# A change to a kernel

A Trainium2 kernel in Tile. Each change is traced through the code before it is run; then its result is given, and at the end why.

## The reference

~~~python
import numpy as np
def setup_inputs():
    batch, seq, dim = 32, 512, 1024
    return {
        "x": np.random.randn(batch, seq, dim).astype(np.float32),
    }
def reference(x: np.ndarray) -> np.ndarray:
    return np.sum(x, axis=-1).astype(np.float32)
import numpy as _np_drawn
_drawn = setup_inputs
def setup_inputs():
    _np_drawn.random.seed(184264718)
    return _drawn()
~~~

## The kernel

This version passes the check below.

~~~python
from contextlib import ExitStack
import concourse.bass as bass
import concourse.tile as tile
from concourse import mybir
from concourse._compat import with_exitstack
def issue_first_load_at_entry(nc):
    main, *rest = nc.main_func.blocks
    SP = mybir.EngineType.SP
    for block in rest:
        insts = list(block.instructions)
        at = next(
            (k for k, i in enumerate(insts) if isinstance(i, mybir.InstDMACopy) and i.engine == SP),
            None,
        )
        if at is None:
            continue
        load = insts.pop(at)
        assert not load.sync_info.on_wait
        block.instructions = insts
        entry = list(main.instructions)
        k = next(k for k, i in enumerate(entry) if isinstance(i, mybir.InstDrain) and i.engine == SP)
        main.instructions = entry[:k] + [load] + entry[k:]
        return
@with_exitstack
def kernel_body(
    ctx: ExitStack,
    tc: tile.TileContext,
    x: bass.AP,
    out: bass.AP,
):
    nc = tc.nc
    nc.at_finalize(issue_first_load_at_entry)
    tc.close()
    tc.compile()
    fp32 = mybir.dt.float32
    P = 128
    batch, seq, dim = x.shape
    rows = batch * seq
    J = rows // P
    BIG = 16
    x_r = x.flatten_outer_dims()
    out_r = out.rearrange("b s -> (b s)")
    ONE = BIG
    TWO = J - ONE
    def region(first, n):
        lo, hi = first * P, (first + n) * P
        return (
            x_r[lo:hi, :].rearrange("(p j) d -> p j d", j=n),
            out_r[lo:hi].rearrange("(p j) -> p j", j=n),
        )
    x_a, out_a = region(0, ONE)
    x_b, out_b = region(ONE, TWO)
    def rows_from(j, n):
        if j < ONE:
            return x_a[:, j : j + n, :]
        return x_b[:, j - ONE : j - ONE + n, :]
    last = J // BIG - 1
    tail = last * BIG
    FIRST = 7
    c, width = 536, 488
    bufs = [
        ctx.enter_context(nc.sbuf_tensor(f"rows_{k}", [P, BIG * dim + 4], fp32))
        for k in range(3)
    ]
    sums = ctx.enter_context(nc.sbuf_tensor("sums", [P, J], fp32))
    unread = [
        ctx.enter_context(nc.psum_tensor(f"unread_{k}", [P, dim], fp32)) for k in range(4)
    ]
    def semaphore(name):
        return ctx.enter_context(nc.semaphore(name=name))
    def block_of(t, a, n):
        return t[:, a * dim : (a + n) * dim].rearrange("p (n d) -> p n d", d=dim)
    def load(dst, src, k):
        sem = semaphore(f"load_{k}")
        nc.sync.dma_start(out=dst, in_=src).then_inc(sem, 16)
        return sem
    summed = semaphore("summed")
    def vec(j, block):
        n = block.shape[1]
        return nc.vector.tensor_reduce(
            out=sums[:, j : j + n],
            in_=block,
            axis=mybir.AxisListType.X,
            op=mybir.AluOpType.add,
        )
    def halves(dst, src):
        n = src.shape[-1] // 2
        return nc.vector.tensor_tensor_reduce(
            out=src[:, :n],
            in0=src[:, :n],
            in1=src[:, n:],
            scale=1.0,
            scalar=0.0,
            op0=mybir.AluOpType.add,
            op1=mybir.AluOpType.add,
            accum_out=dst,
        )
    acts = semaphore("acts")
    n_acts = 0
    def act(j, src, landed=None):
        nonlocal n_acts
        if landed is not None:
            nc.scalar.wait_ge(landed, 16)
        if n_acts >= len(unread):
            nc.scalar.wait_ge(acts, n_acts - len(unread) + 1)
        nc.scalar.activation(
            out=unread[n_acts % len(unread)][:, :],
            in_=src,
            func=mybir.ActivationFunctionType.Copy,
            accum_out=sums[:, j : j + 1],
        ).then_inc(acts, 1)
        n_acts += 1
    t = bufs[0]
    block = block_of(t, 0, FIRST)
    landed = load(block, rows_from(tail, FIRST), "first")
    loads = [(landed, tail, block)]
    for g in range(last):
        t = bufs[(1 + g) % 3]
        if g > 0:
            nc.sync.wait_ge(summed, max(1, g - 1))
        block = block_of(t, 0, BIG)
        loads.append((load(block, rows_from(g * BIG, BIG), g), g * BIG, block))
    a = BIG - 1
    t = bufs[(1 + last) % 3]
    whole = t[:, a * dim + c : BIG * dim + 2]
    part = t[:, a * dim : a * dim + c]
    nc.vector.memset(whole[:, width + 1 :], 0.0)
    for landed, j, block in loads[:-1]:
        nc.vector.wait_ge(landed, 16)
        vec(j, block).then_inc(summed, 1)
    nc.sync.wait_ge(summed, last - 1)
    six = load(block_of(t, FIRST, 6), rows_from(tail + FIRST, 6), "six")
    two = load(block_of(t, FIRST + 6, 2), rows_from(tail + FIRST + 6, 2), "two")
    j = tail + a
    row = rows_from(j, 1)[:, 0, :]
    left = load(part, row[:, :c], "left")
    right = load(whole[:, 1 : width + 1], row[:, c:], "right")
    paired = semaphore("paired")
    pieces = (loads[-1] + (7,), (six, tail + FIRST, block_of(t, FIRST, 6), 2),
              (two, tail + FIRST + 6, block_of(t, FIRST + 6, 2), 1))
    for k, (landed, first, block, n_act) in enumerate(pieces):
        n = block.shape[1]
        nc.vector.wait_ge(landed, 16)
        for q in range(n - n_act):
            op = halves(sums[:, first + q : first + q + 1], block[:, q, :])
            if q == n - n_act - 1:
                op.then_inc(paired, 1)
        for q in range(n - n_act, n):
            act(first + q, block[:, q, :], landed if q == n - n_act else None)
    early = semaphore("early")
    nc.scalar.wait_ge(acts, 7)
    nc.scalar.wait_ge(paired, 1)
    nc.scalar.wait_ge(two, 16)
    nc.scalar.dma_start(out=out_b[:, : TWO - BIG], in_=sums[:, ONE : J - BIG]).then_inc(early, 16)
    nc.scalar.dma_start(out=out_a, in_=sums[:, :ONE]).then_inc(early, 16)
    nc.scalar.wait_ge(early, 32)
    carried = semaphore("carried")
    nc.vector.wait_ge(left, 16)
    halves(whole[:, :1], part).then_inc(carried, 1)
    nc.vector.wait_ge(right, 16)
    nc.vector.wait_ge(carried, 1)
    halves(sums[:, j : j + 1], whole).then_inc(paired, 1)
    stored = semaphore("stored")
    nc.sync.wait_ge(paired, len(pieces) + 1)
    nc.sync.wait_ge(acts, n_acts)
    nc.sync.dma_start(out=out_b[:, TWO - BIG :], in_=sums[:, J - BIG :]).then_inc(stored, 16)
    nc.sync.wait_ge(stored, 16)
_INS = ['x']
_OUTS = [((32, 512), 'float32')]
def kernel(**inputs):
    import numpy as _np
    import concourse.bacc as _bacc
    import concourse.tile as _tile
    from concourse import mybir as _mybir
    from concourse.bass_utils import run_bass_kernel_spmd as _run
    nc = _bacc.Bacc("TRN2", target_bir_lowering=False, num_devices=1)
    arrays, args = {}, []
    for name in _INS:
        a = _np.ascontiguousarray(inputs[name])
        if a.dtype.kind in "iu":
            a = a.astype(_np.int64)
        arrays[f"in_{name}_dram"] = a
        args.append(nc.dram_tensor(f"in_{name}_dram", a.shape, _mybir.dt.from_np(a.dtype), kind="ExternalInput").ap())
    for i, (shape, dtype) in enumerate(_OUTS):
        dt = _mybir.dt.from_np(_np.dtype(dtype))
        args.append(nc.dram_tensor(f"out_{i}_dram", shape, dt, kind="ExternalOutput").ap())
    with _tile.TileContext(nc) as tc:
        kernel_body(tc, *args)
    r = _run(nc, [arrays], core_ids=[0])
    got = tuple(r.results[0][f"out_{i}_dram"] for i in range(len(_OUTS)))
    return got[0]
~~~

## The check

Each version is built for the chip and then run in the instruction-level simulator with its race detector on. The run must end, and the outputs must be finite and agree with the reference within bounds. A version can fail by a data race, a semaphore race, a deadlock, NaN or inf, wrong values, a read of memory that it has not written, or a refusal by the build. The simulator fills memory that was never written with NaN and refuses most reads of bytes that still belong to an earlier tile. Tile gives a tile its slot at its first write; tiles of one tag take their slots in the order in which the code first writes them, while other ready work may be reordered; a deadlock over slots is found when the kernel is built.

## Change 1, to the kernel above

~~~diff
--- before.py
+++ after.py
@@ -56,8 +56,7 @@
         return x_b[:, j - ONE : j - ONE + n, :]
     last = J // BIG - 1
     tail = last * BIG
-    FIRST = 7
-    c, width = 536, 488
+    c, width = 464, 560
     bufs = [
         ctx.enter_context(nc.sbuf_tensor(f"rows_{k}", [P, BIG * dim + 4], fp32))
         for k in range(3)
@@ -110,35 +109,38 @@
             accum_out=sums[:, j : j + 1],
         ).then_inc(acts, 1)
         n_acts += 1
-    t = bufs[0]
-    block = block_of(t, 0, FIRST)
-    landed = load(block, rows_from(tail, FIRST), "first")
-    loads = [(landed, tail, block)]
+    loads = []
     for g in range(last):
-        t = bufs[(1 + g) % 3]
-        if g > 0:
-            nc.sync.wait_ge(summed, max(1, g - 1))
+        t = bufs[g % 3]
+        if g == 2:
+            nc.sync.wait_ge(loads[0][0], 16)
+        elif g > 2:
+            nc.sync.wait_ge(summed, g - 2)
         block = block_of(t, 0, BIG)
         loads.append((load(block, rows_from(g * BIG, BIG), g), g * BIG, block))
+    t = bufs[last % 3]
     a = BIG - 1
-    t = bufs[(1 + last) % 3]
+    j = tail + a
     whole = t[:, a * dim + c : BIG * dim + 2]
     part = t[:, a * dim : a * dim + c]
     nc.vector.memset(whole[:, width + 1 :], 0.0)
-    for landed, j, block in loads[:-1]:
+    nc.sync.wait_ge(summed, last - 2)
+    ten = load(block_of(t, 0, 10), rows_from(tail, 10), "ten")
+    four = load(block_of(t, 10, 4), rows_from(tail + 10, 4), "four")
+    line = rows_from(tail + 14, 2).rearrange("p n d -> p (n d)")
+    left = load(t[:, 14 * dim : a * dim + c], line[:, : dim + c], "left")
+    right = load(whole[:, 1 : width + 1], line[:, dim + c :], "right")
+    for landed, first, block in loads[:-1]:
         nc.vector.wait_ge(landed, 16)
-        vec(j, block).then_inc(summed, 1)
-    nc.sync.wait_ge(summed, last - 1)
-    six = load(block_of(t, FIRST, 6), rows_from(tail + FIRST, 6), "six")
-    two = load(block_of(t, FIRST + 6, 2), rows_from(tail + FIRST + 6, 2), "two")
-    j = tail + a
-    row = rows_from(j, 1)[:, 0, :]
-    left = load(part, row[:, :c], "left")
-    right = load(whole[:, 1 : width + 1], row[:, c:], "right")
+        vec(first, block).then_inc(summed, 1)
     paired = semaphore("paired")
-    pieces = (loads[-1] + (7,), (six, tail + FIRST, block_of(t, FIRST, 6), 2),
-              (two, tail + FIRST + 6, block_of(t, FIRST + 6, 2), 1))
-    for k, (landed, first, block, n_act) in enumerate(pieces):
+    landed, first, block = loads[-1]
+    nc.vector.wait_ge(landed, 16)
+    vec(first, block[:, :10, :]).then_inc(paired, 1)
+    for q in range(10, BIG):
+        act(first + q, block[:, q, :], landed if q == 10 else None)
+    pieces = ((ten, tail, block_of(t, 0, 10), 4), (four, tail + 10, block_of(t, 10, 4), 1))
+    for landed, first, block, n_act in pieces:
         n = block.shape[1]
         nc.vector.wait_ge(landed, 16)
         for q in range(n - n_act):
@@ -147,10 +149,11 @@
                 op.then_inc(paired, 1)
         for q in range(n - n_act, n):
             act(first + q, block[:, q, :], landed if q == n - n_act else None)
+    act(j - 1, block_of(t, 14, 1)[:, 0, :], left)
     early = semaphore("early")
-    nc.scalar.wait_ge(acts, 7)
+    nc.scalar.wait_ge(acts, 6)
     nc.scalar.wait_ge(paired, 1)
-    nc.scalar.wait_ge(two, 16)
+    nc.scalar.wait_ge(left, 16)
     nc.scalar.dma_start(out=out_b[:, : TWO - BIG], in_=sums[:, ONE : J - BIG]).then_inc(early, 16)
     nc.scalar.dma_start(out=out_a, in_=sums[:, :ONE]).then_inc(early, 16)
     nc.scalar.wait_ge(early, 32)
~~~

### Trace

1. The hunks in order.
- Hunk 1: `FIRST` goes and `c, width` become 464, 560. This moves the column split of the last row.
- Hunk 2a: the "first" load goes. The loop over g uses `bufs[g % 3]`, with a wait on `loads[0][0]` at g == 2 and on `summed, g - 2` above that.
- Hunk 2b: the tail goes to `bufs[last % 3]` behind `summed, last - 2`. Its loads are now `ten`, `four`, `left` and `right`, with `left` also carrying row 14.
- Hunk 2c: the last big block is split into a `vec` of 10 rows that increments `paired`, and 6 `act` calls. `pieces` becomes two entries.
- Hunk 3: there is an extra `act(j - 1, ..., left)`. The early stores wait for `acts` 6, `paired` 1 and `left` 16.

2. Shapes. rows = 16384, J = 128, ONE = 16, TWO = 112, last = 7, tail = 112, a = 15, j = 127.
- `whole` is columns 15824 to 16385, 562 wide. `part` is 15360 to 15823, 464 wide.
- The memset covers `whole[:, 561:]`, which is column 16385. The buffer has 16388 columns.
- `right` writes `whole[:, 1:561]`, columns 15825 to 16384, which is 560 elements. Its source `line[:, 1488:]` of 2048 is also 560.
- `left` writes columns 14336 to 15823, 1488 elements, from `line[:, :1488]`.
- `halves` splits 464 into 232 + 232 and 562 into 281 + 281. All are even and match.

3. Is `line` a legal view? `rows_from(126, 2)` is `x_b[:, 110:112, :]`. Its steps are 1024 and 1, so n and d merge. Partition stays in dim 0, as the Trainium skill's SBUF page requires of an operand.

4. Slots across the loop. g = 0, 1, 2 take buffers 0, 1, 2. g = 3 takes buffer 0 behind `summed` 1 (block 0 summed). g = 4 takes buffer 1 behind 2. g = 5 takes buffer 2 behind 3. g = 6 takes buffer 0 behind 4, so block 3 is summed. The g == 2 wait only throttles, since buffer 2 is fresh.

The tail takes buffer 1, last read by block 4. `nc.sync.wait_ge(summed, last - 2)` is 5, so blocks 0 to 4 are summed, which closes the reuse. The vector loop runs over `loads[:-1]` and raises `summed` to 6, so no wait on it lacks an increment.

5. Does the entry hoist still find a load with no wait? The first SP DMA is now load 0, issued before any `wait_ge` on sync. `assert not load.sync_info.on_wait` sees the same kind of instruction as before.

6. Rows against columns of `sums`.
- Blocks 0 to 5 give columns 0 to 95.
- Block 6 gives 96 to 105 by `vec` and 106 to 111 by six acts.
- `ten` gives 112 to 117 by halves and 118 to 121 by acts.
- `four` gives 122 to 124 by halves and 125 by act.
- `act(j - 1)` gives 126, and the last `halves` gives 127.
The loops now name their variable `first`, so j stays 127. Every column has exactly one writer.

7. PSUM and `acts`. Four tensors of 4 KiB per partition fill 8 banks, with one writer engine. Act number n waits for `acts` n - 3 before reusing its tensor. The total is 6 + 4 + 1 + 1 = 12 acts. Each source row is either read by an act or overwritten by a `halves`, never both. Landings are waited: row 126 is guarded by `left`, and the later rows of each piece follow the first act's wait on the same queue.

8. The early stores read `sums[:, 16:112]` and `sums[:, :16]`. `acts` 6 covers 106 to 111. `paired` 1 is reached by `vec(first, block[:, :10, :]).then_inc(paired, 1)`, covering 96 to 105. The vector reductions before it precede it on a queue the Trainium skill's PSUM page calls strict FIFO, and blocks 0 to 5 each raise `summed` earlier. These columns are complete. The stores read no column at or above 112, so the tail writers do not touch them.

9. The carried value. `halves(whole[:, :1], part)` waits `left` and raises `carried`. The last `halves` waits `right` and `carried`. `right` begins at `whole[:, 1]`, so it does not touch the carried element. The memset of column 16385 is far earlier on the vector queue, with waits and many operations between.

10. The final store is unchanged in text: `nc.sync.wait_ge(paired, len(pieces) + 1)`. Does its number still cover every increment? Before, `pieces` had three entries, each giving one increment, and the last `halves` gave the fourth, so the wait was for 4.

Now the increments are:
- block 6's `vec`: 1
- `ten` at q == 5: 2
- `four` at q == 2: 3
- `halves(sums[:, j : j + 1], whole).then_inc(paired, 1)`: 4

`len(pieces) + 1` is now 2 + 1 = 3. The wait is met by `four`, before the last row is reduced.

11. Does any other wait order the last `halves` before the store? Sync also waits `acts` 12. The twelfth act depends on `left`, not on `right`, `carried` or any later vector work. Sync issued the `right` load but never waits for its semaphore. The early stores are on scalar and give no edge to this one. So `nc.sync.dma_start(out=out_b[:, TWO - BIG :], in_=sums[:, J - BIG :])` reads columns 112 to 127 while the vector write of column 127 is unordered with it.

12. What would appear first? With the store ahead, column 127 is memory never written (NaN). With the write ahead in time, the value may be right by luck. Rough timing: after `left`, the last act costs about 1 µs, while `right` must land and a 281-element operation must follow, so neither order is assured. The missing edge itself exists on every schedule, and the race detector is on.

13. Weighing: buffers, shapes, PSUM and the early stores close. The one fault is the `paired` threshold of 3 against four increments, leaving the write of `sums[:, 127]` and the final store's read unordered. A data race report is the forecast. An unwritten or NaN read is the less likely first symptom.

Verdict before the run: it fails with a data race (chance of passing: 3 in 100).

### Result

The version failed with a data race.

~~~text
RaceCondition: Single-core race (core 0)
READ(sums) without proper synchronization with prior op WRITE(sums) which is DVE instruction #29, but this READ is only synchronized with DVE instructions through #26. The current op is SDMA packets on HWDGE queue of SP (qSPDynamicHW) engines 0,1,2,3,4,5,6,7,8,9,10,11,12,13,14,15 (#11 on engine 0).
Prior Instruction I-160 : DVE TENSOR_TENSOR_REDUCE_ADD_ADD wait:S[carried]>=1 out=[dt.float32@rows_1_set+15824:[[16388, 128], [1, 281]], dt.float32@sums_set+127:[[128, 128], [1, 1]]] in=[dt.float32@rows_1_set+15824:[[16388, 128], [1, 281]], dt.float32@rows_1_set+16105:[[16388, 128], [1, 281]], 0, 1] isa_opcode=174 verify=True op_name=TENSOR_TENSOR_REDUCE_ADD_ADD rd1_en=True subdim=0 shape=CustomDveShape.TTSS imm2=0.0 row=1 perf_max=0 stateful=False 
Current Instruction I-163 :  SP DMACopy wait:S[acts]>=12 out=[dt.float32@out_0_dram_set+2144:[[112, 128], [1, 16]]] in=[dt.float32@sums_set+112:[[128, 128], [1, 16]]] queue=qSPDynamicHW mode=Copy oob_is_err=True cce_op=AluOpType.bypass single_packet=False ant_dge_precooked=True  update:S[stored]+=16
~~~

## Trying a fix

Steps 10 and 11 found this. I-160 is the last `halves`, writing `sums+127` and giving `paired` its fourth increment; I-163 is the store reading `sums+112`, 16 columns, behind a wait for three. The threshold must count block 6's `vec` too: `len(pieces) + 2`.

~~~diff
--- before.py
+++ after.py
@@ -165,5 +165,5 @@
     halves(sums[:, j : j + 1], whole).then_inc(paired, 1)
     stored = semaphore("stored")
-    nc.sync.wait_ge(paired, len(pieces) + 1)
+    nc.sync.wait_ge(paired, len(pieces) + 2)
     nc.sync.wait_ge(acts, n_acts)
     nc.sync.dma_start(out=out_b[:, TWO - BIG :], in_=sums[:, J - BIG :]).then_inc(stored, 16)
~~~

Four increments exist: the 10-row `vec`, the last pair of `ten`, the last pair of `four`, and the final `halves`. A wait for 4 is therefore reachable and places the store after the write of column 127. The scalar wait for `paired` 1 stays sound, since the later increments follow the first on the vector queue. The store is the last reader of `sums`, so little remains that this race could have hidden. Chance of passing: 95 in 100.

The patched version passed the check.

The run confirms that a wait for 4 on `paired` can be met and that the check then finds no fault; the patched version was not run on a chip. The patch cures the fault: the four increments cover the columns that the vector engine writes for the final store, beside the acts behind `acts`. It gives up no part of the change, and the code shows no other place to mend.

## Why change 1 failed

A wait for a count orders a reader after a producer only if the count cannot be reached without that producer's increment or one that is ordered after the producer. That follows from the Trainium skill's architecture page, by which the engines run in parallel and synchronize only through semaphores.

In the passing kernel the same line gave 4, because `pieces` held three entries with one increment each, plus the last `halves`. A chip could store column 127 before it is written (not run).

The trace in hindsight. The forecast was right. Steps 10 and 11 decided it.

Step 2, "All are even and match": 281 is odd; the split works because 464 and 562 are even.

Step 3, "as the Trainium skill's SBUF page requires of an operand": `line` is a view of `x` in DRAM, so that rule does not govern it.

Step 7, "Each source row is either read by an act or overwritten by a `halves`": in each partition, rows 0 to 105 are read by `tensor_reduce`.

None of these changes the finding. Step 13 put the race before an unwritten read, as the result shows. Step 8 rests on vector queue order, and the patched version passes with those early stores unchanged.

To carry over. When a change adds, moves or removes an increment of a semaphore, or changes a list whose length sets a wait threshold, count every increment of that semaphore by hand against the threshold. Check that the threshold cannot be met before each write that the reader needs: it must need that write's own increment or one ordered after the write, unless another wait or an explicit drain orders the two.
